# A change to a kernel

A Trainium2 kernel in raw Bass. Each change is traced through the code before it is run; then its result is given, and at the end why.

## The inputs

From the reference program:

~~~python
D_MODEL = 1024
BATCH = 1
SEQ = 512
DEPTH = 2
GRID_W = 64
CTX_LEN = 256
EPS = 1e-6
A_HEADS = 4
A_QK_DIM = 64
A_V_DIM = 2 * A_QK_DIM
B_HEADS = 8
B_HEAD_DIM = 64
A_Q_W = A_HEADS * 2 * A_QK_DIM
A_V_W = A_HEADS * A_V_DIM
B_W = B_HEADS * B_HEAD_DIM
ATTN_SPLITS = [A_Q_W, 2 * A_Q_W, 2 * A_Q_W + A_V_W, 2 * A_Q_W + A_V_W + B_W, 2 * A_Q_W + A_V_W + 2 * B_W]
ATTN_IN_W = 2 * A_Q_W + A_V_W + 3 * B_W
ATTN_OUT_W = A_V_W + B_W
Q_BLOCK = 128
NA_ROWS = 8
NA_COLS = 16
ROPE_BASE = 10000.0
CHUNK = 128
C_GROUPS = 8
C_WIDTH = D_MODEL
C_GROUP_W = C_WIDTH // C_GROUPS
PEER_HEADS = 8
N_KEYS = 128
N_EXPERTS = N_KEYS * N_KEYS
PEER_KEY_DIM = 256
PEER_HALF = PEER_KEY_DIM // 2
PEER_TOPK = 16
PEER_BLOCK = 128
N_ATTN_LAYERS = (DEPTH + 1) // 2
N_CHUNK_LAYERS = DEPTH // 2
kernel_name = "hybrid_diffattn_natten_chunkgmlp_peer_prefix"
_drawn_inputs = setup_inputs
def setup_inputs(seed: int = 0) -> dict:
    key = jax.random.key(seed)
    ks = jax.random.split(key, 26)
    D = D_MODEL
    La, Lc = N_ATTN_LAYERS, N_CHUNK_LAYERS
    def nrm(k, shape, s):
        return jax.random.normal(k, shape, jnp.float32) * s
    return {
        "x": nrm(ks[0], (BATCH, SEQ, D), 1.0),
        "c": nrm(ks[1], (BATCH, D), 1.0),
        "ctx": nrm(ks[2], (BATCH, CTX_LEN, D), 1.0),
        "c_ctx": nrm(ks[3], (D,), 1.0),
        "w_mod": nrm(ks[4], (DEPTH, D, 6 * D), D ** -0.5),
        "b_mod": nrm(ks[5], (DEPTH, 6 * D), 0.02),
        "attn_w_in": nrm(ks[6], (La, D, ATTN_IN_W), D ** -0.5),
        "attn_w_out": nrm(ks[7], (La, ATTN_OUT_W, D), ATTN_OUT_W ** -0.5),
        "lambda_q1": nrm(ks[8], (La, A_QK_DIM), 0.1),
        "lambda_k1": nrm(ks[9], (La, A_QK_DIM), 0.1),
        "lambda_q2": nrm(ks[10], (La, A_QK_DIM), 0.1),
        "lambda_k2": nrm(ks[11], (La, A_QK_DIM), 0.1),
        "subln_g": 1.0 + nrm(ks[12], (La, A_V_DIM), 0.05),
        "na_rpb": nrm(ks[13], (La, B_HEADS, 2 * NA_ROWS - 1, 2 * NA_COLS - 1), 0.5),
        "chunk_w_in": nrm(ks[14], (Lc, D, 2 * C_WIDTH), D ** -0.5),
        "chunk_b_in": nrm(ks[15], (Lc, 2 * C_WIDTH), 0.02),
        "chunk_ln_g": 1.0 + nrm(ks[16], (Lc, C_WIDTH), 0.05),
        "chunk_ln_b": nrm(ks[17], (Lc, C_WIDTH), 0.02),
        "chunk_w_s": nrm(ks[18], (Lc, C_GROUPS, CHUNK, CHUNK), CHUNK ** -0.5),
        "chunk_b_s": 1.0 + nrm(ks[19], (Lc, C_GROUPS, CHUNK), 0.05),
        "chunk_w_out": nrm(ks[20], (Lc, C_WIDTH, D), C_WIDTH ** -0.5),
        "peer_w_query": nrm(ks[21], (DEPTH, D, PEER_HEADS * PEER_KEY_DIM), D ** -0.5),
        "peer_sub_keys": nrm(ks[22], (DEPTH, PEER_HEADS, 2, N_KEYS, PEER_HALF), PEER_HALF ** -0.5),
        "peer_u": nrm(ks[23], (DEPTH, N_EXPERTS, D), D ** -0.5),
        "peer_v": nrm(ks[24], (DEPTH, N_EXPERTS, D), PEER_HEADS ** -0.5),
        "final_norm_g": 1.0 + nrm(ks[25], (D,), 0.05),
    }
def setup_inputs(seed=0):
    import zlib
    import numpy as np
    out = dict(_drawn_inputs(seed))
    spreads = {}
    factors = {'lambda_k1': 5.891, 'lambda_q2': 6.397, 'chunk_b_in': 3.39, 'chunk_ln_b': 4.607}
    for name, (base, spread) in spreads.items():
        noise = np.random.default_rng([zlib.crc32(name.encode()), seed]).standard_normal(out[name].shape)
        drawn = base * np.exp(spread * noise) if base else spread * noise
        out[name] = jnp.asarray(drawn.astype(out[name].dtype))
    for name, factor in factors.items():
        out[name] = (out[name] * factor).astype(out[name].dtype)
    return out
~~~

## The kernel

This version passes the check below. Parts that the changes do not touch are left out, as marked.

~~~python
import math
from contextlib import ExitStack
import numpy as np
import concourse.bass as bass
from concourse import mybir
F32 = mybir.dt.float32
F32R = mybir.dt.float32r
U32 = mybir.dt.uint32
ACT = mybir.ActivationFunctionType
ALU = mybir.AluOpType
AX = mybir.AxisListType.X
P = 128
D = 1024
KT = D // P
T = 512
TT = T // P
TC = 256
TK = T + TC
KK = TK // P
CW = 512
NMOD = 6 * D // CW
GRID_W = 64
NA_ROWS, NA_COLS = 8, 16
HA, HB, DH = 4, 8, 64
QK_SCALE = DH ** -0.5
LAM_INIT = 0.8 - 0.6 * math.exp(-0.3 * 0)
EPS = 1e-6
PH, NKEY, TOPK = 8, 128, 16
HP = 2 * PH
NE = NKEY * NKEY
DEPTH = 2
NEG = -3.0e38
MASKED = -1.0e30
RING = 3
TOK = 8
NB = P // TOK
# ... lines 37 to 45 left out
NHI = NKEY // TOPK
# ... lines 47 to 53 left out
class Chain:
    def __init__(self, eng, sem, start=0):
        self.eng, self.sem, self.n = eng, sem, start
    def __call__(self, ins):
        self.n = self.n + 1
        ins.then_inc(self.sem, 1)
        self.eng.wait_ge(self.sem, self.n)
def backbone(nc, a, out):
    with ExitStack() as ctx:
        def sb(name, kib, shape, dt=F32):
            return nc.alloc_sbuf_tensor_at(name, shape, dt, offset=BASE + int(kib * 1024))
        def sem(name):
            return ctx.enter_context(nc.semaphore(name))
        hT = sb("hT", 0, [P, KT, T])
        mods = sb("mods", 16, [P, DEPTH, 6 * KT, 2])
        ones = sb("ones", 16.75, [P, P])
        ident = sb("ident", 17.25, [P, P])
        iota = sb("iota", 17.75, [P, P])
        cond = sb("cond", 18.25, [P, KT, 2])
        condS = sb("condS", 18.375, [P, KT, 2])
        bmod = sb("bmod", 18.5, [P, DEPTH, 6 * KT])
        fing = sb("fing", 19, [P, KT])
        rinv = sb("rinv", 20, [P, T])
        rms = rinv
        bu = sb("bu", 22, [P, KT])
        iota8 = sb("iota8", 22.75, [P, NHI])
        carrier = sb("carrier", 22.6875, [P, 1])
        iota16 = sb("iota16", 22.125, [P, TOPK])
        lamv = sb("lamv", 22.25, [P, 8])
        sublg = sb("sublg", 22.5, [P, 1])
        subg8 = sb("subg8", 22.53125, [P, 1])
        ones_row = sb("ones_row", 19.25, [1, P])
        lamtmp = sb("lamtmp", 104, [P, 2, DH])
        lamin = sb("lamin", 23, [P, 4, DH])
        xm = sb("xm", 24, [P, KT, T])
        sq = sb("sq", 108, [P, 2, T])
# ... lines 90 to 96 stand in the diff
        kaT = sb("kaT", 64, [P, HA, TK])
        qbT = sb("qbT", 76, [P, HB // 2, T])
        kbT = sb("kbT", 84, [P, HB // 2, TK])
        va = sb("va", 96, [P, KK, CW])
        vb = sb("vb", 108, [P, KK, CW])
        cosT = sb("cosT", 120, [P, T])
        sinT = sb("sinT", 122, [P, T])
        ropein = sb("ropein", 124, [P, 2, T])
        rot = sb("rot", 132, [P, P])
        mask = sb("mask", 132.5, [P, GRID_W])
# ... lines 107 to 149 left out
        S = sb("S", 108, [P, HP, TT, NKEY])
# ... lines 151 to 178 left out
        ps = ctx.enter_context(nc.psum_tensor("ps", [P, 8, T], F32))
        def wide(pair):
            return ps[:, 2 * pair:2 * pair + 2, :].rearrange("p b n -> p (b n)")
        NIN, NOUT, NQ, NGI = 6, 2, 4, 4
# ... lines 183 to 185 left out
        W_IN = 0
# ... lines 187 to 191 left out
        NFIRST = 2 * D // CW
        NCH = DEPTH * NMOD
        slot_of, landed_by, before = [], [], []
        taken = [[] for _ in range(RING + 1)]
        for n, (kind, layer, c) in enumerate(chunks):
# ... lines 197 to 202 left out
        in_jobs = []
        def in_job(kind, c, width, dst, operands):
            rope = sum(job[0] == "rope" for job in in_jobs)
            in_jobs.append((kind, ps[:, len(in_jobs) % 4, 0:width], dst, rope, c, operands))
        def columns(c, f, x):
            slot = slots[W_IN + c]
            return lambda k: (slot[:, k, f * P:(f + 1) * P], x[:, k, :])
        def tokens(c, x, tt):
            slot = slots[W_IN + c]
            return lambda k: (x[:, k, tt * P:(tt + 1) * P], slot[:, k, :])
        for c, (name, dst) in enumerate((("rope", qaT), ("rope", kaT), ("v", va), ("copy", qbT), ("copy", kbT),
                                         ("v", vb))):
            if name == "v":
                for tt in range(TT):
                    in_job("copy", c, CW, dst[:, tt, :], tokens(c, xm, tt))
                for tt in range(TC // P):
                    in_job("copy", c, CW, dst[:, TT + tt, :], tokens(c, xc, tt))
                continue
            for f in range(4):
                in_job(name, c, T, dst[:, f, 0:T], columns(c, f, xm))
            if c in (1, 4):
# ... lines 224 to 230 stand in the diff
        mod_read = sem("mod_read")
        macc_ready = sem("macc_ready")
        cond_ready = sem("cond_ready")
        mod_ready = sem("mod_ready")
        dve_step = sem("dve_step")
# ... lines 236 to 238 left out
        sq_ready = sem("sq_ready")
        sq_used = sem("sq_used")
        ms_ready = sem("ms_ready")
        rms_ready = sem("rms_ready")
# ... lines 243 to 246 left out
        rinv_ready = sem("rinv_ready")
        x_scaled = sem("x_scaled")
        x_ready = sem("x_ready")
# ... lines 250 to 310 left out
        v_gelu = sem("v_gelu")
        v_normed = sem("v_normed")
        u_mm = sem("u_mm")
        u_gelu = sem("u_gelu")
        sv_mm = sem("sv_mm")
# ... lines 316 to 324 stand in the diff
            for qt in range(TT):
                units.append(("diff", h, qt))
        for h in range(HB):
            for qt in range(TT):
                units.append(("near", h, qt))
        job_of = []
        njobs = 0
        for kind, h, qt in units:
            job_of.append(njobs)
# ... lines 334 to 341 stand in the diff
               (W_GIN + 2, u_mm, 4), (W_GIN + 3, u_mm, KT), (W_GOUT, h_mm, KT + 4), (W_GOUT + 1, h_mm, 2 * KT)]
        def mixhi_of(i):
            return mixhi[0 if i < 2 * KT else 1][i % 4]
        def mix_slot(i):
            return slot_of[MIX[i // KT][0]]
# ... lines 347 to 350 left out
        def query_tile(layer, n):
            return slot_of[W_Q[layer] + n // 4], slice(n % 4 * P, n % 4 * P + P)
        def pair_of(m):
            return m // 2 % 3, slice(m % 2 * P, m % 2 * P + P)
        def up_bank(m):
            return ps[:, m % 2, :]
        def hot_bank(half):
            return ps[:, 2 + half % 4, :]
# ... lines 359 to 365 left out
        def chunk_used(n):
            kind, layer, c = chunks[n]
            if kind == "attn_in":
                return proj_mm, sum(job[4] <= c for job in in_jobs)
            if kind == "attn_out":
                return h_mm, 4 * (c + 1)
            if kind == "gate_out":
                return h_mm, KT + 4 * (c + 1)
            if kind == "query":
                return q_mm, layer * HP + 4 * (c + 1)
            return (v_mm, TT * (c + 1)) if c < 2 else (u_mm, 4 * (c - 1))
        block = ctx.enter_context(nc.Block())
        @block.sync
# ... lines 379 to 384 stand in the diff
                kind, layer, c = chunks[n]
# ... lines 386 to 413 stand in the diff
                load_chunk(n)
            for h in range(HB):
                if h < 2:
                    sp.wait_ge(proj_mm, len(in_jobs))
                else:
                    sp.wait_ge(bias_used, h - 1)
                sp.dma_start(btab[:, h % 2, :, :], a["btab"][h]).then_inc(bias_in[h % 2], 16)
            load_chunk(W_Q0 + 2)
            sp.wait_ge(mix_used, 1)
            load_chunk(W_Q0 + 3)
            sp.dma_start(keysT[:, :, :], a["keysT"][0]).then_inc(keys_in, 16)
            load_chunk(W_Q0)
            load_chunk(W_Q0 + 1)
            def load_V(layer, m):
                if m >= 3:
                    sp.wait_ge(V_split, layer * NT + m - 2)
                elif m == 2:
# ... lines 431 to 451 left out
            def peer_loads(layer):
# ... lines 453 to 484 left out
                for m in range(NT):
# ... lines 486 to 491 left out
                    if layer == 0 and 16 <= m < 16 + RING:
                        load_chunk(W_GIN + m - 16)
                    if layer == 0 and m == 24:
                        for dst, name in ((lng, "ln_g"), (lnb, "ln_b"), (bsb, "b_s")):
                            sp.dma_start(dst[tuple(slice(None) for _ in dst.shape)],
# ... lines 497 to 502 left out
            for n in range(W_GIN + RING, len(chunks)):
                load_chunk(n)
            sp.wait_ge(h_mm, KT + 1)
            peer_loads(1)
            for k in range(KT):
                sp.wait_ge(x_scaled, 5 * KT + k + 1)
                sp.dma_start(out[k * P:(k + 1) * P, :], xm[:, k, :]).then_inc(stored, 16)
# ... lines 510 to 519 stand in the diff
                        added, count = ((h_added, n_mixer[0]), (dn_added, n_peer[0]),
                                        (h_added, n_mixer[1]), (dn_added, n_peer[1]))[n - 2]
                        act_e.wait_ge(added, count - KT + k + 1)
                    at_least(act_e, sq_used, n * KT + k - 1)
                    nc.scalar.activation(sq[:, k % 2, 0:width], src[:, k, :], ACT.Square).then_inc(sq_ready, 1)
# ... lines 525 to 533 stand in the diff
                    nc.scalar.activation(to[:, k, :], dst[:, k, :], ACT.Identity,
                                         bias=mods[:, layer, sh + k, who:who + 1]).then_inc(x_ready, 1)
            def split_mix(i0, i1):
                for i in range(i0, i1):
                    n = MIX[i // KT][0]
                    if i % KT == 0:
                        act_e.wait_ge(w_in[slot_of[n]], landed_by[n])
# ... lines 541 to 549 stand in the diff
                    nc.scalar.copy(dst, bank).then_inc(proj_out, 1)
                else:
                    at_least(act_e, rope_out, rope - 1)
                    nc.scalar.copy(ropein[:, rope % 2, :], bank).then_inc(rope_raw, 1)
            act_e.wait_ge(lam_sum, 1)
            nc.scalar.activation(lamv[:, 2:4], lamv[:, 0:2], ACT.Exp).then_inc(lam_exp, 1)
            def evac_probsT(u):
                act_e.wait_ge(probsT_mm, u + 1)
                at_least(act_e, av_mm, u - 1)
                nc.scalar.copy(ATbuf[:, u % 2, :], wide(2)[:, 0:TK]).then_inc(probsT_ready, 1)
            def finish(u):
                evac_probsT(u)
                kind, h, qt = units[u]
                if kind == "diff" and qt == TT - 1:
                    act_e.wait_ge(oms_ready, h + 1)
                    nc.scalar.activation(osq[:, :], osq[:, :], ACT.Sqrt).then_inc(orms_ready, 1)
            for u, (kind, h, qt) in enumerate(units):
                j = job_of[u]
                for m in range(2 if kind == "diff" else 1):
                    act_e.wait_ge(nmax_ready, j + m + 1)
                    first_over = [w for w in range(u) if job_of[w] <= j + m - 4]
                    if first_over:
                        act_e.wait_ge(probs_ready, first_over[-1] + 1)
                    src = wide((j + m) % 2)[:, 0:TK] if kind == "diff" else Sbuf[:, (j + m) % 2, :]
# ... lines 574 to 578 left out
            act_e.wait_ge(av_mm, HEAD_END)
# ... lines 580 to 582 left out
            act_e.wait_ge(o_normed, HA)
            act_e.wait_ge(o_out, len(units))
# ... lines 585 to 587 left out
            def split_query(layer, n):
                w = W_Q[layer] + n // 4
                slot, cols = query_tile(layer, n)
                if n % 4 == 0:
                    act_e.wait_ge(w_in[slot], landed_by[w])
                if n >= 3:
                    act_e.wait_ge(q_mm, layer * HP + n - 2)
# ... lines 595 to 598 left out
            def peer_route(layer):
                def scores_out(n):
                    i = layer * HP + n
                    act_e.wait_ge(score_done, i + 1)
                    nc.scalar.copy(S[:, n, :, :].rearrange("p r n -> p (r n)"), ps[:, 4 + n % 2, :]
                                   ).then_inc(S_ready, 1)
                def split_U(m):
                    slot, cols = pair_of(m)
                    act_e.wait_ge(U_in[slot], 16 * sum(w % 3 == slot for w in range(m // 2 + 1))
                                  + 16 * layer * sum(w % 3 == slot for w in range(NG)))
                    if m >= 3:
                        act_e.wait_ge(up_mm, layer * NT + m - 2)
                    else:
                        act_e.wait_ge(q_mm, layer * HP + HP + m - 2)
                    nc.scalar.copy(Uhi[(HP + m) % 3][:, :, :], Uraw[slot][:, :, cols]).then_inc(U_hi, 1)
                split_query(layer, 2)
                for n in range(HP):
                    i = layer * HP + n
                    act_e.wait_ge(q_mm, i + 1)
                    at_least(act_e, score_done, i - 1)
                    nc.scalar.copy(qT[n % 2][:, :], ps[:, 2 + n % 2, :]).then_inc(q_out, 1)
# ... lines 620 to 626 left out
                def gelu(m):
                    i = layer * NT + m
                    act_e.wait_ge(up_mm, i + 1)
                    at_least(act_e, act_stored[m % 2], 16 * (i // 2))
                    nc.scalar.activation(act_st[m % 2][:, :], up_bank(m), ACT.Gelu_apprx_tanh).then_inc(act_done, 1)
                def gates_out(b):
# ... lines 633 to 635 left out
                    for i in range(2):
                        half = (layer * TT * NB + b) * 2 + i
                        act_e.wait_ge(G_mm, half + 1)
                        t0 = b * TOK % CHT + 4 * i
                        nc.scalar.copy(G_st[c % 2][:, :, t0:t0 + 4].rearrange("p i t -> p t i"),
                                       hot_bank(half).rearrange("p (t i) -> p t i", t=4)).then_inc(G_out, 1)
                for m in range(NT):
# ... lines 643 to 645 left out
                    if m in EXP_AT:
                        r = EXP_AT[m]
                        act_e.wait_ge(gate_logits, layer * TT + r + 1)
# ... lines 649 to 655 left out
            def split_V(layer, m):
                act_e.wait_ge(V_in[m % 3], 16 * sum(w % 3 == m % 3 for w in range(m + 1))
                              + 16 * layer * sum(w % 3 == m % 3 for w in range(NT)))
                if m >= 3:
                    act_e.wait_ge(dn_mm, layer * (NT - 1) + m - 2)
# ... lines 661 to 664 left out
            def v_out(c):
                for tt in range(TT):
                    act_e.wait_ge(v_mm, c * TT + tt + 1)
                    nc.scalar.activation(vsb[:, tt, c * CW:(c + 1) * CW], ps[:, c * TT + tt, :],
                                         ACT.Gelu_apprx_tanh).then_inc(v_gelu, 1)
            def u_out(c):
                for f in range(4 * c, 4 * c + 4):
                    act_e.wait_ge(u_mm, f + 1)
                    nc.scalar.activation(uT[:, f, :], ps[:, f, :], ACT.Gelu_apprx_tanh,
                                         bias=bu[:, f:f + 1]).then_inc(u_gelu, 1)
# ... lines 675 to 683 left out
            act_e.wait_ge(var_ready, 1)
            nc.scalar.activation(rstd[:, 0, :], rstd[:, 0, :], ACT.Sqrt).then_inc(std_ready, 1)
# ... lines 686 to 690 left out
            for k in range(KT):
                act_e.wait_ge(y_ready, k + 1)
                nc.scalar.copy(yhi[:, k, :], yT[:, k, :]).then_inc(y_hi, 1)
            split_mix(6 * KT + 4, 8 * KT)
            norm(4, lambda: first_queries(1))
            peer_route(1)
            peer_dense(1)
            norm(5)
        @block.tensor
        def _(pe):
# ... lines 701 to 729 stand in the diff
                nc.tensor.matmul(ps[:, 4 + rope % 2, :], rot[:, :], ropein[:, rope % 2, :],
                                 start=True, stop=True).then_inc(rope_mm, 1)
            for j, (kind, bank, _, rope, c, operands) in enumerate(in_jobs):
                n = W_IN + c
                chunk_landed(n)
                if j >= 4:
                    before = in_jobs[j - 4]
                    if before[0] == "rope":
# ... lines 738 to 744 stand in the diff
                if j >= 1 and in_jobs[j - 1][0] == "rope":
                    rotate(in_jobs[j - 1][3])
                for i, at in enumerate(MOD_AT):
                    if at == j - 2:
                        modulation(NFIRST + i)
            pe.wait_ge(proj_out, sum(job[0] == "copy" for job in in_jobs))
            pe.wait_ge(rope_out, 2 * HA)
            def scores(u):
                kind, h, qt = units[u]
                for m in range(2 if kind == "diff" else 1):
# ... lines 755 to 763 left out
                    for c0, c1 in ((0, T), (T, TK)):
                        mm = nc.tensor.matmul(wide(j % 2)[:, c0:c1], q[lo:lo + DH, f, qt * P:(qt + 1) * P],
                                              kx[lo:lo + DH, f, c0:c1], start=True, stop=True)
                    mm.then_inc(score_mm, 1)
            def av(u):
# ... lines 769 to 771 left out
                for kt in range(KK):
                    if kind == "diff":
                        dst, v = ps[:, 6, qt * P:(qt + 1) * P], va[:, kt, h * P:(h + 1) * P]
                    else:
                        lo = DH * (h % 2)
                        dst, v = ps[lo:lo + DH, 6, qt * P:(qt + 1) * P], vb[:, kt, h * DH:(h + 1) * DH]
                    mm = nc.tensor.matmul(dst, v, ATbuf[:, u % 2, kt * P:(kt + 1) * P],
                                          start=(kt == 0), stop=(kt == KK - 1))
                mm.then_inc(av_mm, 1)
                if kind == "diff" and qt == TT - 1:
                    pe.wait_ge(osq_ready, h + 1)
                    nc.tensor.matmul(ps[:, 6, :], ones[:, :], osq[:, :], start=True, stop=True).then_inc(osum_mm, 1)
                    pe.wait_ge(oms_ready, h + 1)
            scores(0)
            for u in range(len(units) + 2):
                if u + 1 < len(units):
                    scores(u + 1)
                if 1 <= u <= len(units):
                    pe.wait_ge(probs_ready, u)
                    at_least(pe, probsT_ready, u - 1)
                    for kt in range(KK):
                        mm = nc.tensor.transpose(wide(2)[:, kt * P:(kt + 1) * P],
                                                 Abuf[:, (u - 1) % 2, kt * P:(kt + 1) * P], ident[:, :])
                    mm.then_inc(probsT_mm, 1)
# ... lines 796 to 799 left out
            def mix_products(g, ready, count, tile, sem, bias=None):
                for k in range(KT):
                    pe.wait_ge(mix_split, g * KT + k + 1)
                    pe.wait_ge(ready, count + k + 1)
                    for j in range(4):
                        bank = ps[:, g % 2 * 4 + j, :]
                        for i, (w, x) in enumerate(tile(g, k, j)):
                            mm = nc.tensor.matmul(bank, w, x, start=(k == 0 and i == 0),
                                                  stop=(k == KT - 1 and i == 2 and bias is None))
                        if k == KT - 1:
                            if bias is not None:
                                mm = bias(g, bank)
                            mm.then_inc(sem, 1)
                    if k < KT - 1:
                        mm.then_inc(mix_used, 1)
# ... lines 815 to 829 left out
            def peer_route(layer):
                def key_scores(n):
# ... lines 832 to 834 left out
                    for r in range(TT):
                        mm = nc.tensor.matmul(ps[:, 4 + n % 2, r * P:(r + 1) * P], qT[n % 2][:, r * P:(r + 1) * P],
# ... lines 837 to 839 left out
                for n in range(HP):
# ... lines 841 to 844 left out
                    for k in range(KT):
# ... lines 846 to 848 left out
                        for j, (w, x) in enumerate(((hi, xhi), (hi, xlo), (lo, xhi))):
                            mm = nc.tensor.matmul(ps[:, 2 + n % 2, :], w, x[:, k, :],
# ... lines 851 to 855 left out
                def turn_picks(r):
# ... lines 857 to 859 left out
                    for n in range(4):
                        mm = nc.tensor.transpose(ps[:, 6 + r % 2, n * P:(n + 1) * P],
                                                 pick[r][:, n, :, :].rearrange("p h k -> p (h k)"), ident[:, :])
                    mm.then_inc(pickT_mm, 1)
                def up(m):
# ... lines 865 to 868 left out
                    for k in range(KT):
                        hi, lo = Uhi[(HP + m) % 3][:, k, :], Ulo[slot][:, k, cols]
                        for j, (w, x) in enumerate(((hi, xhi), (hi, xlo), (lo, xhi))):
                            mm = nc.tensor.matmul(up_bank(m), w, x[:, k, :],
                                                  start=(k == 0 and j == 0), stop=(k == KT - 1 and j == 2))
                    mm.then_inc(up_mm, 1)
                def gate_weights(b):
                    n = layer * TT * NB + b
                    pe.wait_ge(hot_ready, n + 1)
                    for i in range(2):
                        half = n * 2 + i
                        at_least(pe, G_out, half - 3)
                        for t in range(4 * i, 4 * i + 4):
                            mm = nc.tensor.matmul(hot_bank(half)[:, t % 4 * P:(t % 4 + 1) * P],
# ... lines 883 to 890 left out
            def peer_dense(layer):
                pe.wait_ge(G_out, (layer + 1) * T // 4)
                pe.wait_ge(pickT_out, (layer + 1) * TT)
                for m in range(NT):
# ... lines 895 to 897 left out
                    for d in range(KT):
# ... lines 899 to 901 left out
                        for j, (w, x) in enumerate(((Vhi, Hhi), (Vhi, Hlo), (Vlo, Hhi))):
                            mm = nc.tensor.matmul(down_bank(d), w[m % 3][:, cols], x[m % 3][:, :],
                                                  start=(m == 0 and j == 0), stop=(m == NT - 1 and j == 2))
                        if m == NT - 1:
                            mm.then_inc(dn_last, 1)
                    if m < NT - 1:
                        mm.then_inc(dn_mm, 1)
# ... lines 909 to 922 left out
            for g in range(KT):
                at_least(pe, y_ready, g - 1)
                for tt in range(TT):
                    mm = nc.tensor.matmul(ps[:, 4 + g % 2, tt * P:(tt + 1) * P], vsb[:, tt, g * P:(g + 1) * P],
                                          wsT[:, g, :], start=True, stop=True)
                mm.then_inc(sv_mm, 1)
# ... lines 929 to 937 left out
        def _(pool):
# ... lines 939 to 965 left out
        @block.vector
        def _(dve):
            step = Chain(dve, dve_step)
            def modulation(layer, n0, n1, who):
                dve.wait_ge(mod_mm, NFIRST if (layer, n0) == (0, 0) else NCH)
# ... lines 971 to 977 stand in the diff
                    if n0 <= sc < n1:
# ... lines 979 to 994 stand in the diff
                hi, lo = SPLIT_AS[n]
                for k in range(KT):
                    dve.wait_ge(x_ready, n * KT + k + 1)
                    nc.vector.scalar_tensor_tensor(out=lo[:, k, :], in0=dst[:, k, :],
                                                   scalar=mods[:, layer, sh + k, who:who + 1],
                                                   in1=hi[:, k, :].bitcast(F32), op0=ALU.add, op1=ALU.subtract
                                                   ).then_inc(x_split, 1)
            def sum_chunk(i):
                at_least(dve, mod_mm, i - 1)
                for half in range(2):
# ... lines 1005 to 1033 stand in the diff
                        if at == j - 1:
                            sum_chunk(NFIRST + i)
                if kind != "rope":
                    continue
                dve.wait_ge(rope_raw, rope + 1)
                at_least(dve, rope_out, rope)
                step(nc.vector.tensor_tensor(ropetmp[:, 0, :], ropein[:, rope % 2, :], cosT[:, :], ALU.mult))
                dve.wait_ge(rope_mm, rope + 1)
                step(nc.vector.tensor_tensor(ropetmp[:, 1, :], ps[:, 4 + rope % 2, :], sinT[:, :], ALU.mult))
                nc.vector.tensor_tensor(dst, ropetmp[:, 0, :], ropetmp[:, 1, :], ALU.add).then_inc(rope_out, 1)
            modulation(0, g1, 6 * KT, 1)
            modulation(1, 0, 6 * KT, 1)
# ... lines 1046 to 1048 left out
            step(nc.vector.tensor_scalar(lamv[:, 5:6], lamv[:, 4:5], -LAM_INIT, None, ALU.add))
            def maxima(u):
                kind, h, qt = units[u]
                for m in range(2 if kind == "diff" else 1):
# ... lines 1053 to 1058 left out
                    if kind == "diff":
                        step(nc.vector.tensor_reduce(mx[:, j:j + 1], wide(j % 2)[:, 0:TK], AX, ALU.max))
                        nc.vector.tensor_scalar(nmx[:, j:j + 1], mx[:, j:j + 1], -QK_SCALE, None,
                                                ALU.mult).then_inc(nmax_ready, 1)
# ... lines 1063 to 1065 left out
                    bias = nc.vector.scalar_tensor_tensor(
# ... lines 1067 to 1075 left out
                    nc.vector.tensor_scalar(nmx[:, j:j + 1], mx[:, j:j + 1], -1.0, None,
                                            ALU.mult).then_inc(nmax_ready, 1)
            def probabilities(u):
# ... lines 1079 to 1084 left out
                dst = Abuf[:, u % 2, :]
                if kind == "diff":
# ... lines 1087 to 1089 left out
                    nc.vector.scalar_tensor_tensor(out=dst, in0=Ebuf[:, j % 4, :], scalar=rz[:, j:j + 1], in1=dst,
                                                   op0=ALU.mult, op1=ALU.add).then_inc(probs_ready, 1)
                else:
                    nc.vector.tensor_scalar(dst, Ebuf[:, j % 4, :], rz[:, j:j + 1], None,
                                            ALU.mult).then_inc(probs_ready, 1)
            def outputs(u):
# ... lines 1096 to 1103 left out
                nc.vector.tensor_copy(oT[:, h, cols], ps[:, 6, cols]).then_inc(o_out, 1)
# ... lines 1105 to 1107 left out
                nc.vector.tensor_tensor(osq[:, :], oT[:, h, :], oT[:, h, :], ALU.mult).then_inc(osq_ready, 1)
# ... lines 1109 to 1138 left out
            def peer_route(layer):
                def picks(r):
# ... lines 1141 to 1164 left out
                    for a0, a1, nb in ((0, FULL, TOPK), (FULL, TOPK, SHORT)):
                        shape = [P, PH, a1 - a0, nb]
# ... lines 1167 to 1187 left out
                    shape = [P, PH, TOPK, TOPK]
# ... lines 1189 to 1217 left out
                def one_hots(r):
                    tile = layer * TT + r
                    dve.wait_ge(pickT_out, tile + 1)
                    for half in range(2):
# ... lines 1222 to 1227 left out
                        shape = [P, P // 2, NHI]
# ... lines 1229 to 1332 left out
    axis, half, i = d // 32, d % 32 // 16, d % 16
# ... lines 1334 to 1337 left out
    rot = np.zeros((P, P), f)
    rot[p + 16 * (1 - 2 * half), p] = 2 * half - 1
    col = p % GRID_W
    first = np.clip(col - NA_COLS // 2, 0, GRID_W - NA_COLS)[:, None]
    key = np.arange(GRID_W)[None, :]
    mask = np.where((key >= first) & (key < first + NA_COLS), 0.0, MASKED).astype(f)
    return {
        "ones": np.full((P, P), 1.0 / D, f), "ident": np.eye(P, dtype=f),
        "iota": np.tile(np.arange(P, dtype=f), (P, 1)), "iota16": np.tile(np.arange(TOPK, dtype=f), (P, 1)),
        "iota8": np.tile(np.arange(0, NKEY, TOPK, dtype=f), (P, 1)),
# ... lines 1348 to 1392 left out
~~~

## The check

Each version is built for the chip and then run in the instruction-level simulator with its race detector on. The run must end, and the outputs must be finite and agree with the reference within bounds. A version can fail by a data race, a semaphore race, a deadlock, NaN or inf, wrong values, a read of memory that it has not written, or a refusal by the build. The simulator fills memory that was never written with NaN and refuses most reads of bytes that still belong to an earlier tile. The race detector takes semaphore waits and drains, with what follows from them, as order. Queue order serves between TensorE's matmuls and transposes, except in the row-tile case below; on another engine it does not order a compute instruction's write after an earlier compute instruction's read, whatever the distance. It also counts as data races, when nothing orders them, two engines on one PSUM bank and 32-partition quadrant, reads included; two matmuls from different row tiles of one tiling mode into one bank and quadrant; and two Pool instructions in which different Q7 cores both read or both write the same 16 partitions, the cores being counted from each operand's start partition. A wait on an engine's compute instruction covers its earlier compute instructions. Most reads of SBUF or PSUM bytes last written under another tensor's name are refused, padding included.

## Change 1, to the kernel above

~~~diff
--- before.py
+++ after.py
@@ -90,7 +90,8 @@
         ring = [sb(f"ring{n}", 134 + 16 * n, [P, KT, CW]) for n in range(RING + 1)]
         modw = [sb(f"modw{n}", at, [P, KT // 2, CW]) for n, at in enumerate((182, 190, 48))]
         macc = sb("macc", 128, [P, 2, CW])
-        maccx = sb("maccx", 56, [P, 2, CW])
+        modall = sb("modall", 56, [P, 2 * D // CW, KT, CW])
+        rinvc = sb("rinvc", 124, [P, TC])
         xc = sb("xc", 40, [P, KT, TC])
         ctxT = sb("ctxT", 48, [P, KT, TC])
         qaT = sb("qaT", 56, [P, HA, T])
@@ -224,7 +225,10 @@
                 for f in range(4):
                     in_job("copy", c, TC, dst[:, f, T:TK], columns(c, f, xc))
         consts_in = sem("consts_in")
-        x_in = sem("x_in")
+        h_in = sem("h_in")
+        ctx_in = sem("ctx_in")
+        tab_in = sem("tab_in")
+        modall_in = sem("modall_in")
         w_in = [sem(f"w_in{n}") for n in range(RING + 1)]
         mod_mm = sem("mod_mm")
         mod_in = [sem(f"mod_in{n}") for n in range(3)]
@@ -316,9 +320,9 @@
         y_ready = sem("y_ready")
         stored = sem("stored")
         NH1 = 2 * NFIRST
-        mslot = [m % 2 if m < NH1 else m % 3 for m in range(2 * NCH)]
-        mbefore = [max([w for w in range(m) if mslot[w] == mslot[m]], default=None) for m in range(2 * NCH)]
-        mlanded = [16 * (1 + sum(mslot[w] == mslot[m] for w in range(m))) for m in range(2 * NCH)]
+        mslot = [m % 3 for m in range(2 * NCH)]
+        mbefore = [m - 3 if m - 3 >= NH1 else None for m in range(2 * NCH)]
+        mlanded = [16 * (1 + sum(mslot[w] == mslot[m] for w in range(NH1, m))) for m in range(2 * NCH)]
         MOD_AT = [1 + i * (len(in_jobs) - 5) // (NCH - NFIRST) for i in range(NCH - NFIRST)]
         units = []
         for h in range(HA):
@@ -334,8 +338,9 @@
             njobs += 2 if kind == "diff" else 1
         HEAD_END = HA * TT
         sh1, sc1, g1, sh2, sc2, g2 = [KT * n for n in range(6)]
-        NORMS = [(ctxT, TC, xc, 0, sh1, sc1, 1), (hT, T, xm, 0, sh1, sc1, 0), (hT, T, xm, 0, sh2, sc2, 0),
+        NORMS = [(hT, T, xm, 0, sh1, sc1, 0), (ctxT, TC, xc, 0, sh1, sc1, 1), (hT, T, xm, 0, sh2, sc2, 0),
                  (hT, T, xm, 1, sh1, sc1, 0), (hT, T, xm, 1, sh2, sc2, 0), (hT, T, xm, None, None, None, 0)]
+        RINV = [rinv, rinvc, rinv, rinv, rinv, rinv]
         NORM_BANK = [6, 6, 0, 2, 0, 2]
         SPLIT_AS = {2: (xhi, xlo), 3: (ghi, glo), 4: (xhi, xlo)}
         MIX = [(W_OUT, h_mm, 4), (W_OUT + 1, h_mm, KT), (W_GIN, v_mm, TT), (W_GIN + 1, v_mm, 2 * TT),
@@ -379,6 +384,7 @@
         def _(sp):
             sp.dma_start(cond[:, :, :], a["cond"]).then_inc(consts_in, 16)
             sp.dma_start(bmod[:, :, :], a["b_mod"]).then_inc(consts_in, 16)
+            sp.dma_start(ones[:, :], a["ones"]).then_inc(consts_in, 16)
             def load_chunk(n):
                 if before[n] is not None:
                     sp.wait_ge(*chunk_used(before[n]))
@@ -386,28 +392,34 @@
                 sp.dma_start(slots[n][:, :, :],
                              a[kind][layer].rearrange("(k p) n -> p k n", p=P)[:, :, c * CW:(c + 1) * CW]
                              ).then_inc(w_in[slot_of[n]], 16)
-            sp.dma_start(hT[:, :, :], a["xT"].rearrange("(k p) t -> p k t", p=P)).then_inc(x_in, 16)
-            sp.dma_start(ctxT[:, :, :], a["ctxT"].rearrange("(k p) t -> p k t", p=P)).then_inc(x_in, 16)
-            for dst, name in ((ones, "ones"), (ident, "ident"), (iota, "iota"), (iota16, "iota16"), (iota8, "iota8"),
-                              (fing, "final_g"), (bu, "bu"), (cosT, "cosT"), (sinT, "sinT"), (rot, "rot"),
-                              (mask, "mask"), (sublg, "subln_g"), (lamin, "lam"), (ones_row, "ones_row")):
-                sp.dma_start(dst[tuple(slice(None) for _ in dst.shape)], a[name]).then_inc(x_in, 16)
+            sp.dma_start(hT[:, :, :], a["xT"].rearrange("(k p) t -> p k t", p=P)).then_inc(h_in, 16)
+            sp.dma_start(ctxT[:, :, :], a["ctxT"].rearrange("(k p) t -> p k t", p=P)).then_inc(ctx_in, 16)
+            for c in range(NFIRST):
+                sp.dma_start(modall[:, c, :, :],
+                             a["w_mod"][0].rearrange("(k p) n -> p k n", p=P)[:, :, c * CW:(c + 1) * CW]
+                             ).then_inc(modall_in, 16)
+                if c == 0:
+                    for dst, name in ((cosT, "cosT"), (sinT, "sinT"), (rot, "rot"), (lamin, "lam"),
+                                      (sublg, "subln_g")):
+                        sp.dma_start(dst[tuple(slice(None) for _ in dst.shape)], a[name]).then_inc(tab_in, 16)
+                if c >= 2:
+                    load_chunk(W_IN + c - 2)
+            for dst, name in ((ident, "ident"), (iota, "iota"), (iota16, "iota16"), (iota8, "iota8"),
+                              (fing, "final_g"), (bu, "bu"), (mask, "mask"), (ones_row, "ones_row")):
+                sp.dma_start(dst[tuple(slice(None) for _ in dst.shape)], a[name]).then_inc(tab_in, 16)
             def load_mod_half(m):
                 if mbefore[m] is not None:
-                    sp.wait_ge(mod_read, mbefore[m] + 1)
-                if m >= NH1 and mslot[m] == 2 and mbefore[m] is None:
-                    sp.wait_ge(x_scaled, KT)
+                    sp.wait_ge(mod_read, mbefore[m] - NH1 + 1)
+                elif mslot[m] == 2:
+                    sp.wait_ge(x_scaled, 2 * KT)
                 layer, c, half = m // (2 * NMOD), m // 2 % NMOD, m % 2
                 sp.dma_start(modw[mslot[m]][:, :, :],
                              a["w_mod"][layer].rearrange("(k p) n -> p k n", p=P)[
                                  :, half * KT // 2:(half + 1) * KT // 2, c * CW:(c + 1) * CW]
                              ).then_inc(mod_in[mslot[m]], 16)
-            for m in range(NH1):
-                load_mod_half(m)
-            events = [(-1 if before[n] is None else chunk_used(before[n])[1], "chunk", n) for n in range(NIN)]
-            events += [(0 if mbefore[m] < NH1 else MOD_AT[mbefore[m] // 2 - NFIRST] + 1, "half", m)
-                       for m in range(NH1, 2 * NCH) if mbefore[m] is not None]
-            events += [(0, "half", m) for m in range(NH1, 2 * NCH) if mbefore[m] is None]
+            events = [(-1 if before[n] is None else chunk_used(before[n])[1], "chunk", n) for n in range(2, NIN)]
+            events += [(0 if mbefore[m] is None else MOD_AT[mbefore[m] // 2 - NFIRST] + 1, "half", m)
+                       for m in range(NH1, 2 * NCH)]
             for _, what, n in sorted(events):
                 (load_chunk if what == "chunk" else load_mod_half)(n)
             for n in range(W_OUT, W_OUT + NOUT):
@@ -510,10 +522,13 @@
             sp.wait_ge(stored, 16 * KT)
         @block.scalar
         def _(act_e):
-            act_e.wait_ge(consts_in, 32)
+            act_e.wait_ge(consts_in, 48)
             nc.scalar.activation(condS[:, :, :], cond[:, :, :], ACT.Silu).then_inc(cond_ready, 1)
-            act_e.wait_ge(x_in, 16 * 16)
             def norm(n, while_summed=None):
+                stats(n, while_summed)
+                if NORMS[n][4] is not None:
+                    shift(n)
+            def stats(n, while_summed=None):
                 src, width, dst, layer, sh, sc, who = NORMS[n]
                 for k in range(KT):
                     if n >= 2:
@@ -525,9 +540,9 @@
                 if while_summed is not None:
                     while_summed()
                 act_e.wait_ge(ms_ready, n + 1)
-                nc.scalar.activation(rms[:, 0:width], rms[:, 0:width], ACT.Sqrt).then_inc(rms_ready, 1)
-                if sh is None:
-                    return
+                nc.scalar.activation(RINV[n][:, 0:width], RINV[n][:, 0:width], ACT.Sqrt).then_inc(rms_ready, 1)
+            def shift(n):
+                src, width, dst, layer, sh, sc, who = NORMS[n]
                 for k in range(KT):
                     act_e.wait_ge(x_scaled, n * KT + k + 1)
                     to = SPLIT_AS[n][0] if n in SPLIT_AS else dst
@@ -541,9 +556,13 @@
                     if i >= 4:
                         act_e.wait_ge(*mix_read(i - 4))
                     nc.scalar.copy(mixhi_of(i)[:, :], slots[n][:, i % KT, :]).then_inc(mix_hi, 1)
+            act_e.wait_ge(h_in, 16)
+            stats(0)
+            act_e.wait_ge(ctx_in, 16)
+            stats(1)
             act_e.wait_ge(mod_ready, 1)
-            norm(0)
-            norm(1)
+            shift(0)
+            shift(1)
             for j, (kind, bank, dst, rope, _, _) in enumerate(in_jobs):
                 act_e.wait_ge(proj_mm, j + 1)
                 if kind == "copy":
@@ -701,29 +720,38 @@
             def chunk_landed(n):
                 pe.wait_ge(w_in[slot_of[n]], landed_by[n])
             def modulation(i):
-                pe.wait_ge(macc_ready, i + 1)
+                pe.wait_ge(macc_ready, i - NFIRST + 1)
                 if i == NFIRST:
                     pe.wait_ge(mod_ready, 1)
                 for j in range(4):
-                    for who, acc in enumerate((macc, maccx) if i < NFIRST else (macc,)):
-                        col = (4 * i + j) * 2 + who
-                        mm = nc.tensor.matmul(ps[:, 7, col:col + 1], acc[:, i % 2, j * P:(j + 1) * P],
-                                              ones[:, 0:1], start=True, stop=True)
+                    col = (4 * i + j) * 2
+                    mm = nc.tensor.matmul(ps[:, 7, col:col + 1], macc[:, i % 2, j * P:(j + 1) * P],
+                                          ones[:, 0:1], start=True, stop=True)
                 mm.then_inc(mod_mm, 1)
-            pe.wait_ge(x_in, 16 * 16)
-            for i in range(NFIRST):
-                modulation(i)
+            def modulation_by_rows(i):
+                pe.wait_ge(modall_in, 16 * (i + 1))
+                for j in range(4):
+                    col = (4 * i + j) * 2
+                    for k in range(KT):
+                        mm = nc.tensor.matmul(ps[:, 7, col:col + 2], modall[:, i, k, j * P:(j + 1) * P],
+                                              condS[:, k, :], start=(k == 0), stop=(k == KT - 1))
+                mm.then_inc(mod_mm, 1)
             def norm(n):
                 width = NORMS[n][1]
                 for k in range(KT):
                     pe.wait_ge(sq_ready, n * KT + k + 1)
                     nc.tensor.matmul(ps[:, NORM_BANK[n], 0:width], ones[:, :], sq[:, k % 2, 0:width],
                                      start=(k == 0), stop=(k == KT - 1)).then_inc(sq_used, 1)
+            pe.wait_ge(consts_in, 48)
+            pe.wait_ge(cond_ready, 1)
             norm(0)
-            pe.wait_ge(rinv_ready, 1)
+            pe.wait_ge(ms_ready, 1)
             norm(1)
+            for i in range(NFIRST):
+                pe.wait_ge(modall_in, 16 * (i + 1))
+                modulation_by_rows(i)
+            pe.wait_ge(tab_in, 16 * 13)
             pe.wait_ge(rinv_ready, 2)
-            pe.wait_ge(x_ready, 2 * KT)
             def rotate(rope):
                 pe.wait_ge(rope_raw, rope + 1)
                 at_least(pe, rope_out, rope - 1)
@@ -738,7 +766,11 @@
                         pe.wait_ge(rope_raw, before[3] + 1)
                     else:
                         pe.wait_ge(proj_out, j - 3 - before[3])
+                if c == 1 and in_jobs[j - 1][4] == 0:
+                    pe.wait_ge(x_ready, 2 * KT)
                 for k in range(KT):
+                    if j == 0:
+                        pe.wait_ge(x_ready, k + 1)
                     w, x = operands(k)
                     mm = nc.tensor.matmul(bank, w, x, start=(k == 0), stop=(k == KT - 1))
                 mm.then_inc(proj_mm, 1)
@@ -971,7 +1003,7 @@
                 col = 2 * 6 * KT * layer
                 sums = ps[:, 7, col + 2 * n0:col + 2 * n1].rearrange("p (n w) -> p n w", w=2)[:, :, 0:who]
                 step(nc.vector.scalar_tensor_tensor(
-                    out=mods[:, layer, n0:n1, 0:who], in0=sums, scalar=float(D),
+                    out=mods[:, layer, n0:n1, 0:who], in0=sums, scalar=1.0 if (layer, n0) == (0, 0) else float(D),
                     in1=bmod[:, layer, n0:n1].unsqueeze(2).to_broadcast([P, n1 - n0, who]),
                     op0=ALU.mult, op1=ALU.add))
                 for sc in (sc1, sc2):
@@ -979,16 +1011,23 @@
                         step(nc.vector.tensor_scalar(mods[:, layer, sc:sc + KT, 0:who],
                                                      mods[:, layer, sc:sc + KT, 0:who], 1.0, None, ALU.add))
             def norm(n):
+                stats(n)
+                scaled(n)
+            def stats(n):
+                width, inv = NORMS[n][1], RINV[n]
+                dve.wait_ge(sq_used, (n + 1) * KT)
+                nc.vector.tensor_scalar(inv[:, 0:width], ps[:, NORM_BANK[n], 0:width], EPS, None, ALU.add
+                                        ).then_inc(ms_ready, 1)
+                dve.wait_ge(rms_ready, n + 1)
+                nc.vector.reciprocal(inv[:, 0:width], inv[:, 0:width]).then_inc(rinv_ready, 1)
+            def scaled(n):
                 src, width, dst, layer, sh, sc, who = NORMS[n]
-                dve.wait_ge(sq_used, (n + 1) * KT)
-                nc.vector.tensor_scalar(rms[:, 0:width], ps[:, NORM_BANK[n], 0:width], EPS, None, ALU.add).then_inc(ms_ready, 1)
-                dve.wait_ge(rms_ready, n + 1)
-                nc.vector.reciprocal(rinv[:, 0:width], rms[:, 0:width]).then_inc(rinv_ready, 1)
+                inv = RINV[n]
                 dve.wait_ge(rinv_ready, n + 1)
                 for k in range(KT):
                     scale = fing[:, k:k + 1] if sc is None else mods[:, layer, sc + k, who:who + 1]
                     nc.vector.scalar_tensor_tensor(out=dst[:, k, :], in0=src[:, k, :], scalar=scale,
-                                                   in1=rinv[:, 0:width], op0=ALU.mult, op1=ALU.mult
+                                                   in1=inv[:, 0:width], op0=ALU.mult, op1=ALU.mult
                                                    ).then_inc(x_scaled, 1)
                 if n not in SPLIT_AS:
                     return
@@ -1005,29 +1044,28 @@
                     m = 2 * i + half
                     dve.wait_ge(mod_in[mslot[m]], mlanded[m])
                     for k in range(KT // 2):
-                        for who, acc in enumerate((macc, maccx) if i < NFIRST else (macc,)):
-                            w, c = modw[mslot[m]][:, k, :], condS[:, half * (KT // 2) + k, who:who + 1]
-                            if m % 2 == 0 and k == 0:
-                                ins = nc.vector.tensor_scalar(acc[:, i % 2, :], w, c, None, ALU.mult)
-                            else:
-                                ins = nc.vector.scalar_tensor_tensor(out=acc[:, i % 2, :], in0=w, scalar=c,
-                                                                     in1=acc[:, i % 2, :], op0=ALU.mult, op1=ALU.add)
+                        w, c = modw[mslot[m]][:, k, :], condS[:, half * (KT // 2) + k, 0:1]
+                        if half == 0 and k == 0:
+                            ins = nc.vector.tensor_scalar(macc[:, i % 2, :], w, c, None, ALU.mult)
+                        else:
+                            ins = nc.vector.scalar_tensor_tensor(out=macc[:, i % 2, :], in0=w, scalar=c,
+                                                                 in1=macc[:, i % 2, :], op0=ALU.mult, op1=ALU.add)
                         if k < KT // 2 - 1:
                             step(ins)
                     ins.then_inc(mod_read, 1)
-                    dve.wait_ge(mod_read, m + 1)
+                    dve.wait_ge(mod_read, m - NH1 + 1)
                 dve.sem_inc(macc_ready, 1)
-            dve.wait_ge(x_in, 16 * 16)
+            dve.wait_ge(consts_in, 48)
+            stats(0)
+            stats(1)
+            modulation(0, 0, g1, 2)
+            dve.sem_inc(mod_ready, 1)
+            scaled(0)
+            scaled(1)
+            dve.wait_ge(tab_in, 16 * 13)
             step(nc.vector.tensor_tensor(lamtmp[:, :, :], lamin[:, 0:4:2, :], lamin[:, 1:4:2, :], ALU.mult))
             step(nc.vector.tensor_reduce(lamv[:, 0:2], lamtmp[:, :, :], AX, ALU.add))
             nc.vector.tensor_scalar(subg8[:, :], sublg[:, :], 1.0 - LAM_INIT, None, ALU.mult).then_inc(lam_sum, 1)
-            dve.wait_ge(cond_ready, 1)
-            for i in range(NFIRST):
-                sum_chunk(i)
-            modulation(0, 0, g1, 2)
-            dve.sem_inc(mod_ready, 1)
-            norm(0)
-            norm(1)
             for j, (kind, _, dst, rope, _, _) in enumerate(in_jobs):
                 if j >= 1:
                     for i, at in enumerate(MOD_AT):
~~~

### Trace

1. The diff, hunk by hunk:
   - Buffers: `maccx` goes. `modall` arrives at 56 KiB with shape [P, 4, 8, 512], and `rinvc` at 124 KiB with shape [P, 256].
   - Semaphores: `x_in` is split into `h_in`, `ctx_in` and `tab_in`, and `modall_in` is new.
   - `mslot`, `mbefore` and `mlanded` count from `NH1` = 8.
   - `NORMS` 0 and 1 are swapped, and `RINV` picks `rinvc` for norm 1.
   - SP: `ones` joins `consts_in`. Four `modall` loads, the tables and ring chunks 0 and 1 are issued early, and the event list is rebuilt.
   - ACT: `norm` is split into `stats` and `shift`, with `stats(0)` and `stats(1)` before `mod_ready`.
   - PE: `modulation_by_rows` writes bank 7 from `modall` and `condS`. `norm(0)` and `norm(1)` come first. New `x_ready` waits stand in the projection loop.
   - DVE: the modulation scale is 1.0 for the first call, `norm` is split, `sum_chunk` uses only `macc`, and the lambda work moves later.

2. Counts of the split semaphores. `consts_in` gets cond, bmod and ones, so 48, which ACT, PE and DVE all wait for. `tab_in` gets 5 inside c == 0 plus 8 after the loop, so 13, matching `16 * 13`. `modall_in` gets one increment of 16 per chunk on one shared semaphore, with waits of `16 * (i + 1)`. The Trainium skill's page on DMA bandwidth and descriptors warns that when two DMAs in flight share a semaphore, an intermediate total can be reached while the earlier one has not fully landed. `pe.wait_ge(modall_in, 16)` with four loads in flight has that form. The passing kernel's `w_in` and `mod_in` are per slot. This is suspicious for C or B; it is weighed at the end.

3. Footprint of `modall`. One chunk is 8 * 512 * 4 = 16384 bytes, so four make 64 KiB, covering 56 to 120 KiB. Chunk 0 is 56 to 72, chunk 1 is 72 to 88, chunk 2 is 88 to 104, chunk 3 is 104 to 120. Residents of that range in the opening and the projections: `qaT` 56, `kaT` 64, `qbT` 76, `kbT` 84, `va` 96, `vb` 108, `lamtmp` 104 to 104.5, and `sq = sb("sq", 108, [P, 2, T])`, whose size is 2 * 512 * 4 = 4 KiB, so 108 to 112.

4. Do the projection outputs collide with `modall`? They are written after `proj_mm`, which PE reaches only after the last `modulation_by_rows(3)`. `lamtmp` is written by DVE after `modulation(0, 0, g1, 2)`, which waits `mod_mm` >= 4 = NFIRST, after PE's last read. These overlaps are ordered.

5. Is `sq` ordered against chunk 3? ACT runs `act_e.wait_ge(h_in, 16)` and then `stats(0)`. At k = 0 it writes `sq[:, 0, 0:512]`, 108 to 110 KiB, and at k = 1 it writes 110 to 112. `at_least(act_e, sq_used, n * KT + k - 1)` only ties ACT to PE. PE reads `sq[:, k % 2, 0:width]` after `sq_ready`. At k = 7 slot 1 is used again. `stats(1)` writes the first 1 KiB of each slot after `ctx_in`.
   On SP, c = 3 issues `sp.dma_start(modall[:, c, :, :], ...)`. Printed lines before it are the DMA issues of cond, bmod, ones, hT, ctxT, three `modall` chunks, five tables and `load_chunk(W_IN + 0)`. `load_chunk` waits only when `before[n]` is set, and the first ring chunk has no predecessor. No wait on `sq_used`, `ms_ready` or `rinv_ready` stands between.

6. Could anything order them from the other side? ACT would have to be ordered after chunk 3, by a wait for `modall_in` >= 64 or by what follows from other waits, before touching `sq`. ACT never waits `modall_in`. PE waits it only after `norm(0)` and `norm(1)`. Chunk 3 of `modall` covers k = 2 (108 to 110 KiB) and k = 3 (110 to 112 KiB) exactly over the two `sq` slots. The DMA write and the ACT writes plus PE reads of `sq` are therefore unordered, on every schedule. Depending on timing, either `sq` is overwritten by weights or the weights by squares.

7. The remaining buffers. `rinvc` is 124 to 125 KiB and shares bytes with `ropein`. ACT writes `ropein` after `shift(1)`, which waits `x_scaled` up to 16, after DVE's last read of `rinvc`. That is ordered. `modw[2]` at 48 to 56 lies over `ctxT`; `sp.wait_ge(x_scaled, 2 * KT)` covers its last reader in `scaled(1)`, and ACT's squares precede it through `sq_used`.

8. PSUM. Both first norms use bank 6, and `pe.wait_ge(ms_ready, 1)` puts DVE's read before norm 1's first matmul. Bank 7 is read by DVE after `mod_mm` >= 4. The next PE write there, `modulation(4)`, waits `mod_ready`. The two-column output suits `condS[:, k, :]`, and the sums arrive unscaled, which the factor 1.0 fits; later calls still use `float(D)`, since `ones` holds 1/D.

9. Later counts. `macc_ready` restarts as i - 4 + 1. `mod_read` becomes m - 8 + 1, and SP's `mbefore[m] - NH1 + 1` agrees: m = 11 waits for half 8, value 1. `mlanded` for m = 8 is 16, for m = 11 is 32. In the job loop, j = 0 waits `x_ready` k + 1 and j = 4 waits 16, both from `shift(0)` and `shift(1)`. `shift` needs `x_scaled` and `mod_ready`, which need `mod_mm` from PE before the loop. No cycle appears.

10. Weighing. Step 6 is an unordered write over live bytes with no wait on either side. It is met in the opening phase. Step 2's shared semaphore is a second hazard, met only when PE first uses `modall`. A read of `sq` or `modall` bytes last written under the other name could be reported in the same place, but the missing order is its cause. The forecast is a data race between the load of `modall[:, 3]` and the accesses to `sq`.

Verdict before the run: it fails with a data race (chance of passing: 4 in 100).

### Result

The version failed with a data race.

~~~text
RaceCondition: Single-core race (core 0)
WRITE(sq_70) without proper synchronization with prior op WRITE(modall_79) that updates modall_in to 64, but this WRITE only waited on modall_in >= 0. The prior op is SDMA packets on HWDGE queue of SP (qSPDynamicHW) engines 0,1,2,3,4,5,6,7,8,9,10,11,12,13,14,15 (#14 on engine 0).
Prior Instruction I-220 :  SP DMACopy out=[dt.float32@modall_79_set+12288:[[16384, 128], [512, 8], [1, 512]]] in=[dt.float32@in_w_mod_set+1536:[[6144, 128], [786432, 8], [1, 512]]] queue=qSPDynamicHW mode=Copy oob_is_err=True cce_op=AluOpType.bypass single_packet=False ant_dge_precooked=True  update:S[modall_in]+=16
Current Instruction I-2630 : ACT Activation wait:S[h_in]>=16 out=[dt.float32@sq_70_set:[[1024, 128], [1, 512]]] in=[dt.float32@hT_49_set:[[4096, 128], [1, 512]], 0, 1, 0] func=ActivationFunctionType.Square  update:S[sq_ready]++1
~~~

## Trying a fix

Steps 5 and 6: `sq_70` is `sq` in `stats(0)`, its Square waiting only on `h_in`; `modall_79_set+12288` is chunk 3, bringing `modall_in` to 64. Early norms borrow idle `macc`. Step 2's shared count is mended with one semaphore per chunk.

~~~diff
--- before.py
+++ after.py
@@ -229,5 +229,5 @@
         ctx_in = sem("ctx_in")
         tab_in = sem("tab_in")
-        modall_in = sem("modall_in")
+        modall_in = [sem(f"modall_in{n}") for n in range(NFIRST)]
         w_in = [sem(f"w_in{n}") for n in range(RING + 1)]
         mod_mm = sem("mod_mm")
@@ -342,4 +342,5 @@
                  (hT, T, xm, 1, sh1, sc1, 0), (hT, T, xm, 1, sh2, sc2, 0), (hT, T, xm, None, None, None, 0)]
         RINV = [rinv, rinvc, rinv, rinv, rinv, rinv]
+        SQ = [macc, macc, sq, sq, sq, sq]
         NORM_BANK = [6, 6, 0, 2, 0, 2]
         SPLIT_AS = {2: (xhi, xlo), 3: (ghi, glo), 4: (xhi, xlo)}
@@ -398,5 +399,5 @@
                 sp.dma_start(modall[:, c, :, :],
                              a["w_mod"][0].rearrange("(k p) n -> p k n", p=P)[:, :, c * CW:(c + 1) * CW]
-                             ).then_inc(modall_in, 16)
+                             ).then_inc(modall_in[c], 16)
                 if c == 0:
                     for dst, name in ((cosT, "cosT"), (sinT, "sinT"), (rot, "rot"), (lamin, "lam"),
@@ -537,5 +538,5 @@
                         act_e.wait_ge(added, count - KT + k + 1)
                     at_least(act_e, sq_used, n * KT + k - 1)
-                    nc.scalar.activation(sq[:, k % 2, 0:width], src[:, k, :], ACT.Square).then_inc(sq_ready, 1)
+                    nc.scalar.activation(SQ[n][:, k % 2, 0:width], src[:, k, :], ACT.Square).then_inc(sq_ready, 1)
                 if while_summed is not None:
                     while_summed()
@@ -730,5 +731,5 @@
                 mm.then_inc(mod_mm, 1)
             def modulation_by_rows(i):
-                pe.wait_ge(modall_in, 16 * (i + 1))
+                pe.wait_ge(modall_in[i], 16)
                 for j in range(4):
                     col = (4 * i + j) * 2
@@ -741,5 +742,5 @@
                 for k in range(KT):
                     pe.wait_ge(sq_ready, n * KT + k + 1)
-                    nc.tensor.matmul(ps[:, NORM_BANK[n], 0:width], ones[:, :], sq[:, k % 2, 0:width],
+                    nc.tensor.matmul(ps[:, NORM_BANK[n], 0:width], ones[:, :], SQ[n][:, k % 2, 0:width],
                                      start=(k == 0), stop=(k == KT - 1)).then_inc(sq_used, 1)
             pe.wait_ge(consts_in, 48)
@@ -749,5 +750,4 @@
             norm(1)
             for i in range(NFIRST):
-                pe.wait_ge(modall_in, 16 * (i + 1))
                 modulation_by_rows(i)
             pe.wait_ge(tab_in, 16 * 13)
~~~

`macc` covers 128 to 132 KiB, outside `modall`, with the same shape as `sq`. DVE first writes it in `sum_chunk(4)`, after `stats(1)` has waited for `sq_used` 16, so the borrowed reads are finished. Each chunk now has its own count of 16, at the price of three more semaphores. A left-out tensor at 128 KiB in the opening, the semaphore budget or a later fault hidden by this one remains possible. Chance of passing: 83 in 100.

The patched version passed the check.

The patched version passed, so the borrowed `macc` and the four separate semaphores hold together in the check; it was not run on a chip. The patch cures the fault and keeps the early loads of `modall` and the early norms. No wait is added, since DVE's first write of `macc` already comes after `stats(1)`. No run tested the semaphore edits alone, so their need is not proven by a run.

## Why change 1 failed

The rule is behind the message: a write needs to be ordered, by waits or drains, with what follows from them, after the earlier DMA write to the same bytes. The Trainium skill's DMA page gives the completion semaphore as the ordering available to a kernel author.

In the kernel before the change, these weights went to `modw`, whose buffers share no bytes with `sq`, and `norm` came after `mod_ready`.

A chip can be harmed: weights landing over squares, or squares over weights, give wrong sums (not run).

The trace in hindsight. The forecast was right, and steps 3, 5 and 6 decided it. Step 1 is wrong on a point that does not bear on the race: `mslot` is `m % 3` over all halves, and only `mbefore` and `mlanded` count from `NH1`. The result confirms that no wait orders ACT's first Square after chunk 3.

The second hazard of step 2, one `modall_in` for four loads in flight, is not reported in the failing run. Among the equal increments of these four loads, one that PE's wait did not count is safe only when it is ordered after that wait or after the increments the wait counted. SP issues the four loads with no wait between them, so a later chunk's increments meet neither condition. The patched version removes this hazard with one semaphore per chunk.

To carry over. When a prefetch buffer is laid over fixed SBUF offsets and a phase is moved ahead of the wait that used to precede it, list every tensor in the buffer's byte range, scratch included, and find the wait, direct or carried through other waits, that orders each access against the load.
